# Router logits from the transposed, un-normalised residual, overlapped with the output projection; FFN norm split between GpSimd and ScalarE

A Trainium2 kernel in raw Bass, reviewed for correctness before it was run.

## The reference

~~~python
import jax, jax.numpy as jnp
from jax import lax
import numpy as np
D_MODEL = 1024
BATCH = 1
SEQ = 512
DEPTH = 1
MIX_WIDTH = D_MODEL
RET_HEADS = 4
RET_DK = MIX_WIDTH // 2 // RET_HEADS
RET_DV = MIX_WIDTH // 2 // RET_HEADS
RET_CHUNK = 128
ATT_HEADS = 4
ATT_DH = MIX_WIDTH // 2 // ATT_HEADS
DILATED_CONFIGS = ((128, 1), (512, 4), (2048, 16))
ATT_BLOCK = 128
ROPE_THETA = 10000.0
N_EXPERTS = 32
TOP_K = 4
D_EXPERT = D_MODEL
SWIGLU_LIMIT = 7.0
SWIGLU_ALPHA = 1.702
MOE_BLOCK = 128
NORM_EPS = 1e-5
IN_SIZES = (RET_HEADS * RET_DK, RET_HEADS * RET_DK, RET_HEADS * RET_DV, RET_HEADS * RET_DV,
            ATT_HEADS * ATT_DH, ATT_HEADS * ATT_DH, ATT_HEADS * ATT_DH)
D_IN = sum(IN_SIZES)
D_CAT = RET_HEADS * RET_DV + ATT_HEADS * ATT_DH
kernel_name = "hybrid_retention_dilated_moe_block"
def rms_norm(x, g):
    xf = x.astype(jnp.float32)
    y = xf * lax.rsqrt(jnp.mean(xf * xf, axis=-1, keepdims=True) + NORM_EPS)
    return (y * g.astype(jnp.float32)).astype(x.dtype)
def rotary(t, pos):
    dh = t.shape[-1]
    inv = ROPE_THETA ** (-jnp.arange(0, dh, 2, dtype=jnp.float32) / dh)
    ang = pos[:, None] * inv[None, :]
    cos = jnp.cos(ang)[None, :, None, :].astype(t.dtype)
    sin = jnp.sin(ang)[None, :, None, :].astype(t.dtype)
    t1, t2 = t[..., : dh // 2], t[..., dh // 2:]
    return jnp.concatenate([t1 * cos - t2 * sin, t1 * sin + t2 * cos], axis=-1)
def retention_chunkwise(q, k, v):
    B, S, H, Dk = q.shape
    Dv = v.shape[-1]
    C = RET_CHUNK
    N = S // C
    log_g = jnp.log1p(-(2.0 ** (-5.0 - jnp.arange(H, dtype=jnp.float32))))
    idx = jnp.arange(C, dtype=jnp.float32)
    diff = idx[:, None] - idx[None, :]
    intra_decay = jnp.where(diff[None] >= 0, jnp.exp(jnp.maximum(diff, 0.0)[None] * log_g[:, None, None]), 0.0)
    zeta = jnp.exp((C - 1 - idx)[None, :] * log_g[:, None])
    xi = jnp.exp((idx + 1)[None, :] * log_g[:, None])
    chunk_decay = jnp.exp(C * log_g)
    dt = q.dtype
    qc = q.reshape(B, N, C, H, Dk)
    kc = k.reshape(B, N, C, H, Dk)
    vc = v.reshape(B, N, C, H, Dv)
    s = jnp.einsum('bnihd,bnjhd->bnhij', qc, kc) * intra_decay.astype(dt)[None, None]
    intra = jnp.einsum('bnhij,bnjhe->bnihe', s, vc)
    kv = jnp.einsum('bnjhd,bnjhe,hj->nbhde', kc, vc, zeta.astype(dt))
    dec = chunk_decay.astype(dt)[None, :, None, None]
    def step(state, kv_n):
        return state * dec + kv_n, state
    _, state_prev = lax.scan(step, jnp.zeros((B, H, Dk, Dv), dt), kv)
    cross = jnp.einsum('bnihd,nbhde,hi->bnihe', qc, state_prev, xi.astype(dt))
    return (intra + cross).reshape(B, S, H, Dv)
def head_group_norm(o):
    of = o.astype(jnp.float32)
    mu = jnp.mean(of, axis=-1, keepdims=True)
    var = jnp.mean(jnp.square(of - mu), axis=-1, keepdims=True)
    return ((of - mu) * lax.rsqrt(var + NORM_EPS)).astype(o.dtype)
def dilated_branch(q, k, v, window, dilation):
    B, S, H, Dh = q.shape
    n_back = window // dilation
    L = S // dilation
    nb = -(-L // ATT_BLOCK)
    Lp = nb * ATT_BLOCK
    def to_sub(t):
        t = t.reshape(B, L, dilation, H, Dh).transpose(0, 2, 3, 1, 4)
        t = jnp.pad(t, ((0, 0), (0, 0), (0, 0), (0, Lp - L), (0, 0)))
        return t.reshape(B, dilation, H, nb, ATT_BLOCK, Dh)
    qs, ks, vs = to_sub(q), to_sub(k), to_sub(v)
    def with_prev(t):
        prev = jnp.concatenate([jnp.zeros_like(t[:, :, :, :1]), t[:, :, :, :-1]], axis=3)
        return jnp.concatenate([prev, t], axis=4)
    kk, vv = with_prev(ks), with_prev(vs)
    s = jnp.einsum('brhnqc,brhnkc->brhnqk', qs, kk).astype(jnp.float32)
    qi = jnp.arange(ATT_BLOCK)[:, None]
    kj = jnp.arange(2 * ATT_BLOCK)[None, :]
    dist = qi + ATT_BLOCK - kj
    band = (dist >= 0) & (dist <= n_back)
    blk = jnp.arange(nb)[:, None, None]
    valid = band[None] & ((kj[None] >= ATT_BLOCK) | (blk > 0))
    s = jnp.where(valid, s, -jnp.inf)
    m = jnp.max(s, axis=-1, keepdims=True)
    p = jnp.exp(s - m)
    den = jnp.sum(p, axis=-1, keepdims=True)
    o = jnp.einsum('brhnqk,brhnkc->brhnqc', p.astype(v.dtype), vv) / den.astype(v.dtype)
    lse = (m + jnp.log(den))[..., 0]
    o = o.reshape(B, dilation, H, Lp, Dh)[:, :, :, :L].transpose(0, 3, 1, 2, 4).reshape(B, S, H, Dh)
    lse = lse.reshape(B, dilation, H, Lp)[:, :, :, :L].transpose(0, 3, 1, 2).reshape(B, S, H)
    return o, lse
def dilated_mixture(q, k, v):
    outs, lses = [], []
    for window, dilation in DILATED_CONFIGS:
        o, lse = dilated_branch(q, k, v, window, dilation)
        outs.append(o)
        lses.append(lse)
    w = jax.nn.softmax(jnp.stack(lses, axis=0), axis=0)
    o = jnp.stack(outs, axis=0)
    return jnp.sum(w.astype(q.dtype)[..., None] * o, axis=0)
def hybrid_mixer(h, w_in, w_out, pos):
    B, S, _ = h.shape
    proj = h @ w_in
    offsets = list(np.cumsum(IN_SIZES)[:-1])
    rq, rk, rv, rg, aq, ak, av = jnp.split(proj, offsets, axis=-1)
    rq = rotary(rq.reshape(B, S, RET_HEADS, RET_DK), pos)
    rk = rotary(rk.reshape(B, S, RET_HEADS, RET_DK), pos) * (RET_DK ** -0.5)
    rv = rv.reshape(B, S, RET_HEADS, RET_DV)
    ret = head_group_norm(retention_chunkwise(rq, rk, rv)).reshape(B, S, RET_HEADS * RET_DV)
    ret = jax.nn.silu(rg) * ret
    aq = rotary(aq.reshape(B, S, ATT_HEADS, ATT_DH), pos) * (ATT_DH ** -0.5)
    ak = rotary(ak.reshape(B, S, ATT_HEADS, ATT_DH), pos)
    av = av.reshape(B, S, ATT_HEADS, ATT_DH)
    att = dilated_mixture(aq, ak, av).reshape(B, S, ATT_HEADS * ATT_DH)
    return jnp.concatenate([ret, att], axis=-1) @ w_out
def clamped_swiglu_expert(xb, w_gu, b_gu, w_dn, b_dn):
    gu = xb @ w_gu + b_gu
    x_glu, x_lin = gu[..., :D_EXPERT], gu[..., D_EXPERT:]
    x_glu = jnp.minimum(x_glu, SWIGLU_LIMIT)
    x_lin = jnp.clip(x_lin, -SWIGLU_LIMIT, SWIGLU_LIMIT)
    act = x_glu * jax.nn.sigmoid(SWIGLU_ALPHA * x_glu) * (x_lin + 1.0)
    return act @ w_dn + b_dn
def moe_ffn(h, w_router, b_router, w_gate_up, b_gate_up, w_down, b_down):
    B, S, D = h.shape
    T = B * S
    ht = h.reshape(T, D)
    logits = (ht @ w_router + b_router).astype(jnp.float32)
    top_val, top_idx = lax.top_k(logits, TOP_K)
    gates = jax.nn.softmax(top_val, axis=-1).astype(h.dtype)
    A = T * TOP_K
    e_flat = top_idx.reshape(A).astype(jnp.int32)
    g_flat = gates.reshape(A)
    tok_flat = jnp.arange(A, dtype=jnp.int32) // TOP_K
    order = jnp.argsort(e_flat, stable=True)
    e_sorted = e_flat[order]
    counts = jnp.bincount(e_flat, length=N_EXPERTS)
    padded = (counts + MOE_BLOCK - 1) // MOE_BLOCK * MOE_BLOCK
    start = jnp.cumsum(counts) - counts
    pend = jnp.cumsum(padded)
    pstart = pend - padded
    dest = pstart[e_sorted] + (jnp.arange(A, dtype=jnp.int32) - start[e_sorted])
    P = A + N_EXPERTS * MOE_BLOCK
    n_blk = P // MOE_BLOCK
    rows_tok = jnp.zeros((P,), jnp.int32).at[dest].set(tok_flat[order])
    rows_gate = jnp.zeros((P,), h.dtype).at[dest].set(g_flat[order])
    blk_expert = jnp.minimum(
        jnp.searchsorted(pend, jnp.arange(n_blk, dtype=jnp.int32) * MOE_BLOCK, side='right'),
        N_EXPERTS - 1).astype(jnp.int32)
    xb = ht[rows_tok].reshape(n_blk, MOE_BLOCK, D)
    def run_block(args):
        xblk, e = args
        return clamped_swiglu_expert(xblk, w_gate_up[e], b_gate_up[e], w_down[e], b_down[e])
    yb = lax.map(run_block, (xb, blk_expert)).reshape(P, D)
    y = jnp.zeros((T, D), h.dtype).at[rows_tok].add(yb * rows_gate[:, None])
    return y.reshape(B, S, D)
def setup_inputs(seed: int = 0) -> dict:
    key = jax.random.key(seed)
    ks = jax.random.split(key, 12)
    f32 = jnp.float32
    nrm = lambda k, shape, scale: jax.random.normal(k, shape, f32) * scale
    return {
        "x": nrm(ks[0], (BATCH, SEQ, D_MODEL), 1.0),
        "norm_mix_g": 1.0 + nrm(ks[1], (DEPTH, D_MODEL), 0.02),
        "w_in": nrm(ks[2], (DEPTH, D_MODEL, D_IN), D_MODEL ** -0.5),
        "w_out": nrm(ks[3], (DEPTH, D_CAT, D_MODEL), D_CAT ** -0.5),
        "norm_ffn_g": 1.0 + nrm(ks[4], (DEPTH, D_MODEL), 0.02),
        "w_router": nrm(ks[5], (DEPTH, D_MODEL, N_EXPERTS), D_MODEL ** -0.5),
        "b_router": nrm(ks[6], (DEPTH, N_EXPERTS), 0.01),
        "w_gate_up": nrm(ks[7], (DEPTH, N_EXPERTS, D_MODEL, 2 * D_EXPERT), D_MODEL ** -0.5),
        "b_gate_up": nrm(ks[8], (DEPTH, N_EXPERTS, 2 * D_EXPERT), 0.01),
        "w_down": nrm(ks[9], (DEPTH, N_EXPERTS, D_EXPERT, D_MODEL), D_EXPERT ** -0.5),
        "b_down": nrm(ks[10], (DEPTH, N_EXPERTS, D_MODEL), 0.01),
        "norm_final_g": 1.0 + nrm(ks[11], (D_MODEL,), 0.02),
    }
def reference(x, norm_mix_g, w_in, w_out, norm_ffn_g, w_router, b_router,
              w_gate_up, b_gate_up, w_down, b_down, norm_final_g):
    S = x.shape[1]
    pos = jnp.arange(S, dtype=jnp.float32)
    for l in range(DEPTH):
        x = x + hybrid_mixer(rms_norm(x, norm_mix_g[l]), w_in[l], w_out[l], pos)
        x = x + moe_ffn(rms_norm(x, norm_ffn_g[l]), w_router[l], b_router[l],
                        w_gate_up[l], b_gate_up[l], w_down[l], b_down[l])
    return rms_norm(x, norm_final_g)
_drawn_inputs = setup_inputs
def setup_inputs(seed=0):
    import zlib
    import numpy as np
    out = dict(_drawn_inputs(seed))
    spreads = {}
    factors = {'b_gate_up': 8.0, 'b_down': 8.0, 'norm_final_g': 2.828}
    for name, (base, spread) in spreads.items():
        noise = np.random.default_rng([zlib.crc32(name.encode()), seed]).standard_normal(out[name].shape)
        drawn = base * np.exp(spread * noise) if base else spread * noise
        out[name] = __import__('jax').numpy.asarray(drawn.astype(out[name].dtype))
    for name, factor in factors.items():
        out[name] = (out[name] * factor).astype(out[name].dtype)
    return out
~~~

## The kernel before

This version passed the check below.

Parts that the change does not touch are left out, as marked.

~~~python
import concourse.bass as bass
from concourse import mybir
import numpy as np
F32 = mybir.dt.float32
F32R = mybir.dt.float32r
U32 = mybir.dt.uint32
I32 = mybir.dt.int32
ALU = mybir.AluOpType
ACT = mybir.ActivationFunctionType
AX = mybir.AxisListType
P = 128
S = 512
D = 1024
NC = S // P
KD = D // P
H = 4
DH = 128
GW = H * DH
E = 32
TOPK = 4
EPS = 1e-5
LIMIT = 7.0
ALPHA = 1.702
SCALE = float(DH) ** -0.5
BIG_NEG = -1.0e30
KU = 4
UW = 512
UNIT = KU * UW
RAW = 4
SPLIT = 3
RQ, RK, RV, RG, AQ, AK, AV = range(7)
GROUPS = [AQ, AK, AV, RV, RQ, RK, RG]
NG = len(GROUPS)
RET = 8 * NG - 6
U_OUT = 2 * NG
U_MOE = U_OUT + 4
U_GU = 8
U_DN = 4
U_E = U_GU + U_DN
U_LOOP = U_MOE + U_GU
U_ALL = U_MOE + E * U_E
NOVER = 15
NBLK = S // P
C_ID = 0
C_TRI = C_ID + P
C_ONE = C_TRI + P
C_IOTA = C_ONE + P
C_TOK = C_IOTA + E
C_DEST = C_TOK + NC * TOPK
C_SEL = C_DEST + NC * TOPK
C_OVE = C_SEL + 40
C_OVC = C_OVE + 3 * E
C_NUM = C_OVC + 3 * E
C_SMALL = C_NUM + 16
M_COS = 0
M_SIN = M_COS + NC * DH
M_W = M_SIN + NC * DH
M_NEG = M_W + S
M_SMALL = M_NEG + S
# ... lines 60 to 97 left out
def build(nc, x, norm_mix_g, w_in, w_out, norm_ffn_g, w_router, b_router,
# ... lines 99 to 104 left out
    h_rows = nc.dram_tensor("h_rows", [S, D], F32).ap()
    table_d = nc.dram_tensor("slot_table", [S * E, 4], U32).ap()
    y_rows = nc.dram_tensor("y_rows", [S * TOPK, D], F32).ap()
# ... lines 108 to 125 left out
    K = 1024
# ... lines 127 to 136 left out
    prob, _ = place(area + 86 * K, "prob", [3, S])
    probT, _ = place(area + 92 * K, "probT", [S])
    mix, o = place(area + 94 * K, "mix", [M_SMALL])
    assert o <= nc.sbuf_usable_end, (o, nc.sbuf_usable_end)
    xn, _ = place(area + 32 * K, "xn", [NC, D])
    catT_hi, _ = place(area, "catT_hi", [KD, S], F32R)
    catT_lo, _ = place(area + 16 * K, "catT_lo", [KD, S], F32R)
    cat_ret, _ = place(area + 48 * K, "cat_ret", [NC, GW])
    st0, _ = place(area + 86 * K, "st0", [1280])
    st1, _ = place(area + 80 * K, "st1", [1280])
    decay23, _ = place(area + 94 * K, "decay23", [2, S])
    decay01, _ = place(area + 98 * K, "decay01", [2, S])
    hnT, _ = place(area, "hnT", [KD, S])
    hn, _ = place(area + 32 * K, "hn", [NC, D])
    g_row, _ = place(area + 64 * K, "g_row", [D])
    wr, o = place(area + 72 * K, "wr", [KD, E])
    br, o = place(o, "br", [E])
    logits, o = place(o, "logits", [NC, E])
    onehot, o = place(o, "onehot", [NC * TOPK, E])
    masks, o = place(o, "masks", [NC, E])
    prod, o = place(o, "prod", [NC * TOPK, E])
    top8, o = place(o, "top8", [NC, 8])
    idx8, o = place(o, "idx8", [NC, 8], U32)
    idxf, o = place(o, "idxf", [NC * TOPK])
    posk, o = place(o, "posk", [NC * TOPK])
    rowf, o = place(o, "rowf", [NC * TOPK])
    gates, o = place(o, "gates", [NC, TOPK])
    assert o <= area + 80 * K
    row_idx, o = place(area + 68 * K, "row_idx", [NC * TOPK], U32)
    rows, o = place(o, "rows", [NC * TOPK, 4], U32)
    counts, o = place(o, "counts", [E])
    ovf, o = place(o, "ovf", [3 * E])
    ovr, o = place(o, "ovr", [3 * E])
    ovt, o = place(o, "ovt", [3 * E])
    ov_out, o = place(o, "ov_out", [2, 16])
    assert o <= area + 72 * K
    ov_eq, _ = place(area + 80 * K, "ov_eq", [16, 3 * E])
    tab, _ = place(area + 16 * K, "tab", [NBLK * E, 4], U32)
    xT_hi, _ = place(area + 24 * K, "xT_hi", [KD, P], F32R)
    xT_lo, _ = place(area + 28 * K, "xT_lo", [KD, P], F32R)
    bias_raw, _ = place(area + 32 * K, "bias_raw", [3 * D])
    xg, _ = place(area + 48 * K, "xg", [D])
    act, _ = place(area + 52 * K, "act", [D])
    actT_hi, _ = place(area + 56 * K, "actT_hi", [KD, P], F32R)
    actT_lo, _ = place(area + 60 * K, "actT_lo", [KD, P], F32R)
    y, _ = place(area + 72 * K, "y", [D])
    glu, o = place(area + 76 * K, "glu", [UW])
    lin, o = place(o, "lin", [UW])
    bias, _ = place(area + 80 * K, "bias", [3 * D], F32R)
# ... lines 186 to 193 left out
    ps = nc.alloc_psum_tensor("ps", [P, 8, UW], F32)
    ident = cst[:, C_ID:C_ID + P]
    ones = cst[:, C_ONE:C_ONE + P]
    def sem(name):
        return nc.alloc_semaphore(name)
# ... lines 199 to 208 left out
    proj = sem("projected")
    drained_v, drained_s = sem("drained_by_vector"), sem("drained_by_scalar")
    rot_s, rot_tr, rot_out = sem("rotated"), sem("rot_transposed"), sem("rot_stored")
    a_score, a_max, a_exp, a_prob = sem("att_scores"), sem("att_max"), sem("att_exp"), sem("att_prob")
    a_tr, a_pT, a_pv, a_out = sem("att_transposed"), sem("att_probT"), sem("att_pv"), sem("att_out")
    dec01_in, dec23_in = sem("decay01_in"), sem("decay23_in")
    r_score, r_st, r_pv, r_copy = sem("ret_scores"), sem("ret_decayed"), sem("ret_pv"), sem("ret_copied")
    g_sig, g_use, g_gate, r_cat = sem("gate_sigmoid"), sem("gate_used"), sem("gate_ready"), sem("ret_ready")
    gn_var, gn_root = sem("group_variance"), sem("group_root")
    c_tr, c_hi, c_lo = sem("cat_transposed"), sem("cat_hi"), sem("cat_lo")
    x1_s = sem("residual_added")
    ffn_g_in, router_in = sem("ffn_gain_in"), sem("router_in")
    hn_s, hn_out, hn_tr, hnT_s = sem("hn_ready"), sem("hn_stored"), sem("hn_transposed"), sem("hnT_ready")
    logit_s, mask_s, pos_s = sem("logits_ready"), sem("masks_ready"), sem("positions_ready")
    top_s, gexp_s, rows_s, rows_out, tab_in = (sem("top_ready"), sem("gate_exp"), sem("rows_ready"),
                                               sem("rows_stored"), sem("table_in"))
    a_read, a_rden = sem("att_scores_read"), sem("att_row_sums")
    v_chain = sem("over_vector_chain")
    bias_in, bias_s, ov_s = sem("bias_in"), sem("bias_ready"), sem("overflow_listed")
    pool = sem("pool_chain")
    sel_gu_s, sel_dn_s = sem("select_gate_up"), sem("select_down")
    gathered, scattered = sem("gathered"), sem("scattered")
    x_tr, x_hi, x_lo = sem("tokens_transposed"), sem("tokens_hi"), sem("tokens_lo")
    glu_s, lin_s, gated_s, sig_s, act_s = (sem("glu_clamped"), sem("lin_clamped"), sem("gated"),
                                           sem("sigmoid_ready"), sem("act_ready"))
# ... lines 234 to 253 left out
    GU_COLS = [0, 2, 1, 3]
# ... lines 255 to 260 left out
            eng.wait_ge(used, 2 * g + 2)
    block = nc.Block()
    with block as block:
        @block.sync
        def _(sp):
            def load(n, i, source):
                if n >= RAW:
                    sp.wait_ge(lo_done, i * U_E + (n - RAW + 1))
                sp.dma_start(raw4(n % RAW), source).then_inc(raw_full[n % RAW], 16)
            for c in range(NC):
                sp.dma_start(x1[:, c, :], x[0, c * P:(c + 1) * P, :]).then_inc(x_in[c], 16)
            for n in range(U_LOOP):
                if n == U_MOE + RAW:
                    for c in range(NC):
                        sp.wait_ge(hn_s, c + 1)
                        sp.dma_start(h_rows[c * P:(c + 1) * P, :], hn[:, c, :]).then_inc(hn_out, 16)
                if n < U_MOE:
                    load(n, 0, mixer_source(n))
                else:
                    u = n - U_MOE
                    load(n, 0, wgu_v[:, 0, GU_COLS[u // 2], KU * (u % 2):KU * (u % 2) + KU, :])
            with sp.Fori(0, E - 1) as i:
                for u in range(U_E):
                    k0 = KU * (u % 2)
                    if u < U_GU:
# ... lines 286 to 294 left out
            with sp.If(total > 0):
                with sp.Fori(0, NOVER) as i:
                    with sp.If(i < total):
                        e = sp.value_load(ov_lists[0:1, 0, bass.ds(i, 1)], min_val=0, max_val=E - 1)
                        for u in range(U_E):
# ... lines 300 to 303 left out
                            else:
                                src = wdn_v[:, bass.ds(e, 1), (u - U_GU) // 2, k0:k0 + KU, :]
                            sp.dma_start(raw4(u % RAW), src.rearrange("p e k c -> p (e k) c")).then_inc(v_full[u % RAW], 16)
            sp.wait_ge(rows_done, 1)
            y_view = y_rows.rearrange("(c p k) d -> c p k d", p=P, k=TOPK)
            for c in range(NC):
                sp.dma_start(picked[c][:, :, :], y_view[c]).then_inc(picked_in[c], 16)
            for c in range(NC):
                sp.wait_ge(f_out, c + 1)
                sp.dma_start(out[0, c * P:(c + 1) * P, :], x1[:, c, :]).then_inc(stored, 16)
            sp.wait_ge(stored, 16 * NC)
        @block.gpsimd
        def _(pl):
            chain = [0]
            def link(ins):
                chain[0] += 1
                ins.then_inc(pool, 1)
                pl.wait_ge(pool, chain[0])
            pl.dma_start(table_d.rearrange("(p r) f -> p (r f)", p=P), empty_d).then_inc(table_empty, 16)
            pl.wait_ge(a_prob, NC * H)
            pl.dma_start(decay01[:, :, :], decay_d[:, 0:2 * S].rearrange("p (h m) -> p h m", h=2)).then_inc(dec01_in, 16)
            pl.wait_ge(rot_s, 16)
            pl.dma_start(decay23[:, :, :], decay_d[:, 2 * S:4 * S].rearrange("p (h m) -> p h m", h=2)).then_inc(dec23_in, 16)
            pl.wait_ge(c_tr, H)
            link(nc.gpsimd.memset(br[:, :], 0.0))
            with nc.allow_non_contiguous_dma(reason="rows of 128 bytes"):
                pl.dma_start(wr[:, :, :], w_router[0].rearrange("(k p) e -> p k e", p=P)).then_inc(router_in, 16)
                pl.dma_start(br[0:1, :], b_router[0:1, :]).then_inc(router_in, 16)
            pl.wait_ge(r_cat, H)
            pl.dma_start(g_row[:, :], norm_ffn_g[0:1, :].to_broadcast([P, D])).then_inc(ffn_g_in, 16)
            pl.wait_ge(c_tr, 2 * H)
            link(nc.gpsimd.memset(xg[:, :], 0.0))
            pl.wait_ge(hn_tr, KD)
            pl.wait_ge(hn_out, 16 * NC)
            link(nc.gpsimd.memset(bias[2 * E:P, :].bitcast(F32), 0.0))
            for r in (0, E):
                pl.dma_start(bias_raw[r:r + E, 0:2 * D], b_gate_up[0]).then_inc(bias_in, 16)
                pl.dma_start(bias_raw[r:r + E, 2 * D:3 * D], b_down[0]).then_inc(bias_in, 16)
            pl.dma_start(g_row[:, :], norm_final_g.rearrange("(o d) -> o d", o=1).to_broadcast([P, D])).then_inc(fin_g_in, 16)
            pl.wait_ge(table_empty, 16)
            pl.wait_ge(rows_s, 1)
            for j in range(NC * TOPK):
                pl.indirect_dma_start(out=table_d, out_offset=bass.IndirectOffsetOnAxis(ap=row_idx[:, j:j + 1], axis=0),
                                      in_=rows[:, j, :], in_offset=None).then_inc(rows_out, 16)
            pl.wait_ge(rows_out, 16 * NC * TOPK)
            pl.dma_start(tab[:, :, :].rearrange("p (b e) f -> p b (e f)", b=NBLK),
                         table_d.rearrange("(b p e) f -> p b (e f)", b=NBLK, p=P)).then_inc(tab_in, 16)
            pl.wait_ge(tab_in, 16)
            def gather(column, done):
                nc.gpsimd.tensor_copy(idx_gather[:, 0:1], tab[:, bass.ds(column, 1), 0])
                pl.drain()
                pl.indirect_dma_start(out=xg[:, :], out_offset=None, in_=h_rows,
                                      in_offset=bass.IndirectOffsetOnAxis(ap=idx_gather[:, 0:1], axis=0),
                                      bounds_check=S - 1, oob_is_err=False).then_inc(done, 16)
            def scatter(column, done):
                nc.gpsimd.tensor_copy(idx_scatter[:, 0:1], tab[:, bass.ds(column, 1), 1])
                pl.drain()
                pl.indirect_dma_start(out=y_rows, out_offset=bass.IndirectOffsetOnAxis(ap=idx_scatter[:, 0:1], axis=0),
                                      in_=y[:, :], in_offset=None,
                                      bounds_check=S * TOPK - 1, oob_is_err=False).then_inc(done, 16)
            def select(tile, column):
                return nc.gpsimd.tensor_copy(tile[:, :], cst[:, bass.ds(C_SEL + column, 1)].to_broadcast([P, P]))
# ... lines 366 to 405 left out
        def _(act_e):
            def hi(n, i=0):
                act_e.wait_ge(raw_full[n % RAW], i * (16 * U_E // RAW) + 16 * (n // RAW + 1))
                if n >= SPLIT:
                    act_e.wait_ge(used, i * U_E + (n - SPLIT + 1))
                nc.scalar.activation(whi[:, n % SPLIT, :], raw[:, n % RAW, :], ACT.Copy).then_inc(hi_done, 1)
            def store_rot(q):
                act_e.wait_ge(rot_tr, q + 1)
                dst = (qT, kT)[(q // NC) % 2]
                c = q % NC
                nc.scalar.activation(dst[:, :, c * P:(c + 1) * P],
                                     ps[:, 4 + q % 2, :].rearrange("p (h t) -> p h t", h=H), ACT.Copy).then_inc(rot_out, 1)
            act_e.dma_start(cst[:, :], small_d).then_inc(cst_in, 16)
            with nc.allow_non_contiguous_dma(reason="1024 gains, one for each feature, onto partitions"):
# ... lines 420 to 430 left out
            for j in range(KD):
                act_e.wait_ge(xT_tr, j + 1)
                nc.scalar.activation(hT_hi[:, j, :], ps[:, 4 + j % 4, :], ACT.Copy,
                                     scale=gmix[:, j:j + 1]).then_inc(hThi_s, 1)
            copied = {AV: avt, RG: rgt, RV: rvt}
            n_rot = 0
            for b in range(8 * NG):
# ... lines 438 to 441 left out
                if RET + 2 <= b < RET + 2 + H:
                    act_e.wait_ge(r_pv, b - RET - 1)
                    h = b - RET - 2
                    nc.scalar.activation(cat_ret[:, :, h * DH:(h + 1) * DH],
                                         ps[:, 7, :].rearrange("p (c d) -> p c d", c=NC), ACT.Copy).then_inc(r_copy, 1)
                if u == 1 and GROUPS[gi] in copied:
                    wait_bank(act_e, gi, c)
                    nc.scalar.activation(copied[GROUPS[gi]][:, c, :], ps[:, c, :], ACT.Copy).then_inc(drained_s, 1)
                if 24 <= b < 24 + NC * H:
                    j = b - 24
                    act_e.wait_ge(a_pv, j + 1)
                    act_e.wait_ge(a_rden, j + 1)
                    nc.scalar.activation(cat_att[:, j % NC, (j // NC) * DH:(j // NC + 1) * DH], ps[:, 7, 0:DH],
                                         ACT.Copy, scale=small[:, 7, j:j + 1]).then_inc(a_out, 1)
                if 20 <= b < 20 + NC * H:
                    j = b - 20
# ... lines 458 to 461 left out
                if 22 <= b < 22 + NC * H:
# ... lines 463 to 465 left out
                    if j:
                        act_e.wait_ge(a_pv, j)
                    nc.scalar.activation(probT[:, 0:kw], ps[:, 6, 0:kw], ACT.Copy).then_inc(a_pT, 1)
                if u == 1 and GROUPS[gi] == RG:
                    act_e.wait_ge(drained_s, 2 * NC + c + 1)
# ... lines 471 to 477 left out
                    n_rot += 1
            for h in range(H):
                act_e.wait_ge(c_tr, h + 1)
                nc.scalar.activation(catT_hi[:, H + h, :], ps[:, 6 + h % 2, :], ACT.Copy).then_inc(c_hi, 1)
            hi(16)
            act_e.wait_ge(gn_var, 1)
            nc.scalar.activation(small[:, 9, :], small[:, 8, :], ACT.Sqrt).then_inc(gn_root, 1)
            for h in range(H):
                act_e.wait_ge(c_tr, H + h + 1)
                nc.scalar.activation(catT_hi[:, h, :], ps[:, 4 + h % 2, :], ACT.Copy).then_inc(c_hi, 1)
            hi(17)
            hi(18)
            hi(19)
            for c in range(NC):
                act_e.wait_ge(x1_s, NC + c + 1)
                nc.scalar.activation(hn[:, c, :], x1[:, c, :], ACT.Square,
                                     accum_out=small[:, 0, c:c + 1]).then_inc(sq, 1)
            act_e.wait_ge(var_s, 2)
            nc.scalar.activation(small[:, 2, 0:NC], small[:, 1, 0:NC], ACT.Sqrt).then_inc(root_s, 1)
            hi(20)
            for j in range(KD):
                act_e.wait_ge(hn_tr, j + 1)
                nc.scalar.activation(hnT[:, j, :], ps[:, 4 + j % 4, :], ACT.Copy).then_inc(hnT_s, 1)
            act_e.wait_ge(top_s, 1)
            nc.scalar.activation(gates[:, :, :], gates[:, :, :], ACT.Exp).then_inc(gexp_s, 1)
            def sigmoid(hn0, i=0):
                act_e.wait_ge(glu_s, i * 2 + (hn0 + 1))
                if hn0 > 0:
                    act_e.wait_ge(act_s, i * 2 + hn0)
                nc.scalar.activation(sig[:, :], glu[:, :], ACT.Sigmoid, scale=ALPHA).then_inc(sig_s, 1)
            def tokens_hi(e, i=0):
                act_e.wait_ge(x_tr, i + (e + 1))
                nc.scalar.activation(xT_hi[:, :, :].rearrange("p k t -> p (k t)"),
                                     ps[:, 6:8, :].rearrange("p b t -> p (b t)"), ACT.Copy).then_inc(x_hi, 1)
            def features_hi(e, i=0):
                act_e.wait_ge(act_tr, i + (e + 1))
                nc.scalar.activation(actT_hi[:, :, :].rearrange("p k t -> p (k t)"),
                                     ps[:, 6:8, :].rearrange("p b t -> p (b t)"), ACT.Copy).then_inc(aT_hi, 1)
            def gated_rows(column, frees, units):
                act_e.wait_ge(used, units)
                act_e.wait_ge(y_free, frees)
                nc.scalar.activation(y[:, :], ps[:, 4:6, :].rearrange("p b t -> p (b t)"), ACT.Copy,
                                     scale=tab[:, bass.ds(column, 1), 2].bitcast(F32)).then_inc(y_s, 1)
            act_e.sem_inc(y_s, 1)
            act_e.wait_ge(tab_in, 16)
# ... lines 523 to 548 left out
            with act_e.If(total > 0):
                with act_e.Fori(0, NOVER) as i:
                    with act_e.If(i < total):
                        column = act_e.value_load(ov_lists[0:1, 1, bass.ds(i, 1)], min_val=0, max_val=NBLK * E - 1)
                        for half in range(2):
                            act_e.wait_ge(v_mid, i * 2 + (half + 1))
                            nc.scalar.activation(sig[:, :], glu[:, :], ACT.Sigmoid, scale=ALPHA).then_inc(v_sig, 1)
                        act_e.wait_ge(v_free, i * U_E + (RAW + U_E))
                        nc.scalar.activation(y[:, :], ps[:, 4:6, :].rearrange("p b t -> p (b t)"), ACT.Copy,
                                             scale=tab[:, bass.ds(column, 1), 2].bitcast(F32)).then_inc(v_y, 1)
            for c in range(NC):
                act_e.wait_ge(f_sum, c + 1)
# ... lines 561 to 565 left out
        def _(v):
            chain = [0]
            def link(ins):
                chain[0] += 1
                ins.then_inc(dve, 1)
                v.wait_ge(dve, chain[0])
            def lo(n, i=0):
                v.wait_ge(hi_done, i * U_E + (n + 1))
                nc.vector.tensor_tensor(wlo[:, n % SPLIT, :], raw[:, n % RAW, :],
# ... lines 575 to 581 left out
            v.wait_ge(sq, NC)
            nc.vector.tensor_scalar(small[:, 1, 0:NC], small[:, 0, 0:NC], 1.0 / D, EPS, ALU.mult, ALU.add).then_inc(var_s, 1)
            v.wait_ge(var_s, 1)
            v.wait_ge(root_s, 1)
            inverse_root(small[:, 1, 0:NC], small[:, 2, 0:NC], small[:, 3, 0:NC], small[:, 13, 0:NC])
            for c in range(NC):
                nc.vector.tensor_scalar(xn[:, c, :], x1[:, c, :], small[:, 3, c:c + 1], None, ALU.mult).then_inc(xn_s, 1)
            lo(0)
            lo(1)
# ... lines 591 to 616 left out
            def decayed(h):
                v.wait_ge(r_score, h + 1)
                v.wait_ge(*((dec01_in, 16) if h < 2 else (dec23_in, 16)))
                if h == 0:
                    v.wait_ge(a_tr, NC * H)
# ... lines 622 to 633 left out
            def head_stats(h):
                v.wait_ge(r_copy, h + 1)
                for c in range(NC):
                    last = nc.vector.bn_stats(stats6[:, h * NC + c, :], cat_ret[:, c, h * DH:(h + 1) * DH])
# ... lines 638 to 643 left out
            for b in range(8 * NG):
# ... lines 645 to 652 left out
                if 21 <= b < 21 + NC * H:
# ... lines 654 to 656 left out
                    nc.vector.tensor_tensor_reduce(out=prob[:, j % 3, 0:kw], in0=prob[:, j % 3, 0:kw],
                                                   in1=mix[:, M_W + S - kw:M_W + S], scale=1.0, scalar=0.0, op0=ALU.mult,
                                                   op1=ALU.add, accum_out=small[:, 6, j:j + 1]).then_inc(a_prob, 1)
                    v.wait_ge(a_prob, j + 1)
                    nc.vector.reciprocal(small[:, 7, j:j + 1], small[:, 6, j:j + 1]).then_inc(a_rden, 1)
                if 20 <= b < 20 + NC * H:
# ... lines 663 to 671 left out
                    v.wait_ge(a_read, j + 1)
                    nc.vector.tensor_scalar(small[:, 5, j:j + 1], small[:, 4, j:j + 1], -SCALE, None, ALU.mult).then_inc(a_max, 1)
                if u == 1 and GROUPS[gi] in (AQ, AK, RQ, RK):
                    rotate(n_rot, b)
                    n_rot += 1
                if u == 1 and GROUPS[gi] == RG:
                    v.wait_ge(g_sig, c + 1)
                    nc.vector.tensor_tensor(rgt[:, c, :], rgt[:, c, :], probT[:, :], ALU.mult).then_inc(g_use, 1)
            head_stats(H - 1)
            for h in range(H):
# ... lines 682 to 684 left out
            nc.vector.tensor_copy(small[:, 14, :], mv[:, :, 0])
            nc.vector.tensor_scalar(small[:, 8, :], mv[:, :, 1], EPS, None, ALU.add).then_inc(gn_var, 1)
            v.wait_ge(gn_var, 1)
            v.wait_ge(gn_root, 1)
            inverse_root(small[:, 8, :], small[:, 9, :], small[:, 15, :], small[:, 13, :])
            v.wait_ge(g_use, NC)
            for h in range(H):
                for c in range(NC):
                    piece = cat_ret[:, c, h * DH:(h + 1) * DH]
                    last = nc.vector.tensor_scalar(piece, piece, small[:, 14, 4 * h + c:4 * h + c + 1],
                                                   small[:, 15, 4 * h + c:4 * h + c + 1], ALU.subtract, ALU.mult)
                link(last)
                piece = cat_ret[:, :, h * DH:(h + 1) * DH]
                nc.vector.tensor_tensor(piece, piece, rgt[:, :, h * DH:(h + 1) * DH], ALU.mult).then_inc(r_cat, 1)
            lo(16)
            for h in range(H):
                v.wait_ge(c_hi, H + h + 1)
                nc.vector.tensor_tensor(catT_lo[:, h, :], ps[:, 4 + h % 2, :], catT_hi[:, h, :].bitcast(F32),
                                        ALU.subtract).then_inc(c_lo, 1)
            lo(17)
            def residual(g):
                for c in range(NC):
                    wait_bank(v, NG + g, c)
                    piece = x1[:, c, g * UW:(g + 1) * UW]
                    nc.vector.tensor_tensor(piece, piece, ps[:, c, :], ALU.add).then_inc(x1_s, 1)
            residual(0)
            lo(18)
            lo(19)
            residual(1)
            v.wait_ge(sq, 2 * NC)
            nc.vector.tensor_scalar(small[:, 1, 0:NC], small[:, 0, 0:NC], 1.0 / D, EPS, ALU.mult, ALU.add).then_inc(var_s, 1)
            v.wait_ge(var_s, 2)
            v.wait_ge(root_s, 2)
            inverse_root(small[:, 1, 0:NC], small[:, 2, 0:NC], small[:, 3, 0:NC], small[:, 13, 0:NC])
            v.wait_ge(ffn_g_in, 16)
            v.wait_ge(x1_s, 2 * NC)
            for c in range(NC):
                nc.vector.scalar_tensor_tensor(out=hn[:, c, :], in0=x1[:, c, :], scalar=small[:, 3, c:c + 1],
                                               in1=g_row[:, :], op0=ALU.mult, op1=ALU.mult).then_inc(hn_s, 1)
            lo(20)
            v.wait_ge(logit_s, 1)
            link(nc.vector.tensor_copy(logits[:, :, :].rearrange("p c e -> p (c e)"), ps[:, 0, 0:NC * E]))
            for c in range(NC):
                last = nc.vector.max(out=top8[:, c, :], in_=logits[:, c, :])
            link(last)
            for c in range(NC):
                last = nc.vector.max_index(out=idx8[:, c, :], in_max=top8[:, c, :], in_values=logits[:, c, :])
            nc.vector.tensor_tensor(gates[:, :, :], top8[:, :, 0:TOPK], top8[:, :, 0:1].to_broadcast([P, NC, TOPK]),
                                    ALU.subtract).then_inc(top_s, 1)
            link(last)
            link(nc.vector.tensor_copy(idxf[:, :].rearrange("p (c k) -> p c k", c=NC), idx8[:, :, 0:TOPK]))
            link(nc.vector.tensor_tensor(onehot[:, :, :], cst[:, C_IOTA:C_IOTA + E].unsqueeze(1).to_broadcast([P, NC * TOPK, E]),
                                         idxf[:, :].unsqueeze(2).to_broadcast([P, NC * TOPK, E]), ALU.is_equal))
            nc.vector.tensor_reduce(out=masks[:, :, :], in_=onehot[:, :, :].rearrange("p (c k) e -> p c e k", c=NC),
                                    op=ALU.add, axis=AX.X).then_inc(mask_s, 1)
            v.wait_ge(gexp_s, 1)
            link(nc.vector.reduce_sum(small[:, 1, 0:NC], gates[:, :, :], axis=AX.X))
# ... lines 742 to 764 left out
            nc.vector.tensor_copy(ov_total[0:1, 0:1], ovr[0:1, 3 * E - 1:3 * E])
            wide = [1, 16, 3 * E]
            link(nc.vector.tensor_tensor(ov_eq[0:1, :, :], ovr[0:1, :].unsqueeze(1).to_broadcast(wide),
                                         cst[0:1, C_NUM:C_NUM + 16].unsqueeze(2).to_broadcast(wide), ALU.is_equal))
            link(nc.vector.tensor_tensor(ov_eq[0:1, :, :], ov_eq[0:1, :, :], ovf[0:1, :].unsqueeze(1).to_broadcast(wide), ALU.mult))
            for k, col in ((0, C_OVE), (1, C_OVC)):
                for r in range(16):
                    last = nc.vector.tensor_tensor_reduce(out=ovt[0:1, :], in0=ov_eq[0:1, r, :], in1=cst[0:1, col:col + 3 * E],
                                                          scale=1.0, scalar=0.0, op0=ALU.mult, op1=ALU.add,
                                                          accum_out=ov_out[0:1, k, r:r + 1])
                    link(last)
            nc.vector.tensor_copy(ov_lists[0:1, :, :], ov_out[0:1, :, :]).then_inc(ov_s, 1)
            v.wait_ge(bias_in, 64)
            link(nc.vector.tensor_copy(bias[0:2 * E, :], bias_raw[0:2 * E, :]))
            nc.vector.tensor_tensor(bias[E:2 * E, :], bias_raw[E:2 * E, :], bias[E:2 * E, :].bitcast(F32),
                                    ALU.subtract).then_inc(bias_s, 1)
            def gate(hn0, units, i=0):
                half = hn0 % 2
                v.wait_ge(used, units)
                if hn0 > 0:
                    v.wait_ge(act_s, i * 2 + hn0)
                nc.vector.tensor_scalar(glu[:, :], ps[:, 2 * half, :], LIMIT, None, ALU.min).then_inc(glu_s, 1)
                nc.vector.tensor_scalar(lin[:, :], ps[:, 2 * half + 1, :], LIMIT, -LIMIT, ALU.min, ALU.max).then_inc(lin_s, 1)
                v.wait_ge(lin_s, i * 2 + (hn0 + 1))
                v.wait_ge(glu_s, i * 2 + (hn0 + 1))
                nc.vector.scalar_tensor_tensor(out=lin[:, :], in0=lin[:, :], scalar=1.0, in1=glu[:, :], op0=ALU.add,
                                               op1=ALU.mult).then_inc(gated_s, 1)
            def activated(hn0, i=0):
                half = hn0 % 2
                v.wait_ge(gated_s, i * 2 + (hn0 + 1))
                v.wait_ge(sig_s, i * 2 + (hn0 + 1))
                nc.vector.tensor_tensor(act[:, half * UW:(half + 1) * UW], lin[:, :], sig[:, :], ALU.mult).then_inc(act_s, 1)
            def tokens_lo(e, i=0):
                v.wait_ge(x_hi, i + (e + 1))
# ... lines 799 to 840 left out
            with v.If(total > 0):
                with v.Fori(0, NOVER) as i:
                    with v.If(i < total):
# ... lines 844 to 846 left out
                        for half in range(2):
                            v.wait_ge(v_act, i * 2 + (half + 1))
                            v.wait_ge(v_free, i * U_E + (RAW + 4 * (half + 1)))
                            nc.vector.tensor_scalar(glu[:, :], ps[:, 2 * half, :], LIMIT, None, ALU.min).then_inc(v_mid, 1)
                            nc.vector.tensor_scalar(lin[:, :], ps[:, 2 * half + 1, :], LIMIT, -LIMIT, ALU.min,
# ... lines 852 to 854 left out
                            nc.vector.scalar_tensor_tensor(out=lin[:, :], in0=lin[:, :], scalar=1.0, in1=glu[:, :],
                                                           op0=ALU.add, op1=ALU.mult).then_inc(v_chain, 1)
                            v.wait_ge(v_chain, i * 4 + (2 * half + 2))
                            v.wait_ge(v_sig, i * 2 + (half + 1))
                            nc.vector.tensor_tensor(act[:, half * UW:(half + 1) * UW], lin[:, :], sig[:, :],
                                                    ALU.mult).then_inc(v_act, 1)
                        v.wait_ge(v_tr, i * 2 + 2)
                        nc.vector.tensor_copy(actT32[:, :, :].rearrange("p k t -> p (k t)"),
# ... lines 863 to 885 left out
        def _(pe):
# ... lines 887 to 976 left out
            def ret_values(h):
# ... lines 978 to 981 left out
                else:
                    pe.wait_ge(r_copy, h)
                st = (st0, st1)[h % 2]
                for qc in range(NC):
# ... lines 986 to 1009 left out
            def transpose_cat(q):
# ... lines 1011 to 1016 left out
                if q == 1:
                    pe.wait_ge(r_copy, H)
                if q >= H:
                    pe.wait_ge(r_cat, q - H + 1)
                h = q % H
                for c in range(NC):
                    last = nc.tensor.transpose(ps[:, bank, c * P:(c + 1) * P], src[:, c, h * DH:(h + 1) * DH], ident)
                last.then_inc(c_tr, 1)
            for q in range(H):
                transpose_cat(q)
            def out_project(n, c):
                g, part = divmod(n - U_OUT, 2)
                if c == 0:
# ... lines 1030 to 1032 left out
                if part == 0 and g == 1:
                    pe.wait_ge(x1_s, c + 1)
                if c == 0:
                    pe.wait_ge(c_lo, H if (part == 0) else 2 * H)
                for k in range(KU):
                    kk = KU * (1 - part) + k
                    w_hi_ap, w_lo_ap = unit_part(n, k)
                    last = three(ps[:, c, :], catT_hi[:, kk, c * P:(c + 1) * P], catT_lo[:, kk, c * P:(c + 1) * P],
                                 w_hi_ap, w_lo_ap, part == 0 and k == 0, part == 1 and k == KU - 1)
                finish(last, part == 1, c == NC - 1)
            for c in range(NC):
                out_project(U_OUT, c)
            for q in range(H, 2 * H):
                transpose_cat(q)
            for n in range(U_OUT + 1, U_MOE):
                for c in range(NC):
                    out_project(n, c)
            for j in range(KD):
                if j == 0:
                    pe.wait_ge(hn_s, NC)
                if j < 4:
                    pe.wait_ge(r_copy, H)
                else:
                    pe.wait_ge(hnT_s, j - 3)
                for c in range(NC):
                    last = nc.tensor.transpose(ps[:, 4 + j % 4, c * P:(c + 1) * P], hn[:, c, j * P:(j + 1) * P], ident)
                last.then_inc(hn_tr, 1)
            pe.wait_ge(hnT_s, KD)
            pe.wait_ge(router_in, 32)
            pe.wait_ge(x1_s, 2 * NC)
            for c in range(NC):
                o = ps[:, 0, c * E:(c + 1) * E]
                mm(o, ones, br[:, :], start=True, stop=False)
                for j in range(KD):
                    last = mm(o, hnT[:, j, c * P:(c + 1) * P], wr[:, j, :], start=False, stop=(j == KD - 1))
            last.then_inc(logit_s, 1)
            pe.wait_ge(mask_s, 1)
            tri = cst[:, C_TRI:C_TRI + P]
            for c in range(NC):
                o = ps[:, 1, c * E:(c + 1) * E]
                for cc in range(c):
                    mm(o, ones, masks[:, cc, :], start=(cc == 0), stop=False)
                mm(o, tri, masks[:, c, :], start=(c == 0), stop=True)
            for c in range(NC):
                last = mm(ps[:, 2, 0:E], ones, masks[:, c, :], start=(c == 0), stop=(c == NC - 1))
            last.then_inc(pos_s, 1)
            def tokens(e, i=0):
                pe.wait_ge(gathered, i * 16 + 16 * (e + 1))
# ... lines 1081 to 1134 left out
            with pe.If(total > 0):
                with pe.Fori(0, NOVER) as i:
                    with pe.If(i < total):
                        def whole_matrix(q, bank, b0, x_t):
                            mm(ps[:, bank, :], sel_gu[:, :], bias[:, b0:b0 + UW], start=True, stop=False)
                            for u in range(2 * q, 2 * q + 2):
                                pe.wait_ge(v_full[u % RAW], i * (16 * U_E // RAW) + 16 * (u // RAW + 1))
                                for k in range(KU):
                                    kk = KU * (u % 2) + k
# ... lines 1144 to 1161 left out
_INS = ["x", "norm_mix_g", "w_in", "w_out", "norm_ffn_g", "w_router", "b_router",
        "w_gate_up", "b_gate_up", "w_down", "b_down", "norm_final_g"]
def kernel(**inputs):
# ... lines 1165 to 1170 left out
    for name in _INS:
        a = _np.ascontiguousarray(inputs[name])
        arrays[f"in_{name}"] = a
        args.append(nc.dram_tensor(f"in_{name}", a.shape, _mybir.dt.from_np(a.dtype), kind="ExternalInput").ap())
    out = nc.dram_tensor("out", (1, S, D), F32, kind="ExternalOutput").ap()
# ... lines 1176 to 1179 left out
~~~

## The change

The router used to wait for the whole FFN norm, then for eight transposes of `hn`, then for all its matmuls. This version folds the FFN gain into the router weights. It transposes each half row of the residual `x1` as soon as it is added and accumulates the logits in two PSUM banks between the pieces of the output projection. The reciprocal RMS and the router bias are applied to the small logits at the end. The normalised rows for the expert gather are built beside this, with the gain on GpSimd and the row scale on ScalarE, and leave for DRAM two weight units later.

~~~diff
--- before.py
+++ after.py
@@ -145,12 +145,13 @@
     st0, _ = place(area + 86 * K, "st0", [1280])
     st1, _ = place(area + 80 * K, "st1", [1280])
     decay23, _ = place(area + 94 * K, "decay23", [2, S])
     decay01, _ = place(area + 98 * K, "decay01", [2, S])
-    hnT, _ = place(area, "hnT", [KD, S])
+    rT, _ = place(area + 48 * K, "rT", [KD, S])
     hn, _ = place(area + 32 * K, "hn", [NC, D])
     g_row, _ = place(area + 64 * K, "g_row", [D])
     wr, o = place(area + 72 * K, "wr", [KD, E])
+    gffn, o = place(o, "gffn", [KD])
     br, o = place(o, "br", [E])
     logits, o = place(o, "logits", [NC, E])
     onehot, o = place(o, "onehot", [NC * TOPK, E])
     masks, o = place(o, "masks", [NC, E])
@@ -169,8 +170,9 @@
     ovr, o = place(o, "ovr", [3 * E])
     ovt, o = place(o, "ovt", [3 * E])
     ov_out, o = place(o, "ov_out", [2, 16])
     assert o <= area + 72 * K
+    squares, _ = place(area + 88 * K, "squares", [D])
     ov_eq, _ = place(area + 80 * K, "ov_eq", [16, 3 * E])
     tab, _ = place(area + 16 * K, "tab", [NBLK * E, 4], U32)
     xT_hi, _ = place(area + 24 * K, "xT_hi", [KD, P], F32R)
     xT_lo, _ = place(area + 28 * K, "xT_lo", [KD, P], F32R)
@@ -217,9 +219,10 @@
     gn_var, gn_root = sem("group_variance"), sem("group_root")
     c_tr, c_hi, c_lo = sem("cat_transposed"), sem("cat_hi"), sem("cat_lo")
     x1_s = sem("residual_added")
     ffn_g_in, router_in = sem("ffn_gain_in"), sem("router_in")
-    hn_s, hn_out, hn_tr, hnT_s = sem("hn_ready"), sem("hn_stored"), sem("hn_transposed"), sem("hnT_ready")
+    hn_s, hn_out, hn_gain = sem("hn_ready"), sem("hn_stored"), sem("hn_times_gain")
+    r_tr, rT_s, wr_s = sem("residual_transposed"), sem("rT_ready"), sem("router_weights_ready")
     logit_s, mask_s, pos_s = sem("logits_ready"), sem("masks_ready"), sem("positions_ready")
     top_s, gexp_s, rows_s, rows_out, tab_in = (sem("top_ready"), sem("gate_exp"), sem("rows_ready"),
                                                sem("rows_stored"), sem("table_in"))
     a_read, a_rden = sem("att_scores_read"), sem("att_row_sums")
@@ -269,9 +272,9 @@
                 sp.dma_start(raw4(n % RAW), source).then_inc(raw_full[n % RAW], 16)
             for c in range(NC):
                 sp.dma_start(x1[:, c, :], x[0, c * P:(c + 1) * P, :]).then_inc(x_in[c], 16)
             for n in range(U_LOOP):
-                if n == U_MOE + RAW:
+                if n == U_MOE + RAW + 2:
                     for c in range(NC):
                         sp.wait_ge(hn_s, c + 1)
                         sp.dma_start(h_rows[c * P:(c + 1) * P, :], hn[:, c, :]).then_inc(hn_out, 16)
                 if n < U_MOE:
@@ -324,17 +327,20 @@
             pl.dma_start(decay01[:, :, :], decay_d[:, 0:2 * S].rearrange("p (h m) -> p h m", h=2)).then_inc(dec01_in, 16)
             pl.wait_ge(rot_s, 16)
             pl.dma_start(decay23[:, :, :], decay_d[:, 2 * S:4 * S].rearrange("p (h m) -> p h m", h=2)).then_inc(dec23_in, 16)
             pl.wait_ge(c_tr, H)
-            link(nc.gpsimd.memset(br[:, :], 0.0))
-            with nc.allow_non_contiguous_dma(reason="rows of 128 bytes"):
+            with nc.allow_non_contiguous_dma(reason="rows of 128 bytes, and 1024 gains onto partitions"):
                 pl.dma_start(wr[:, :, :], w_router[0].rearrange("(k p) e -> p k e", p=P)).then_inc(router_in, 16)
-                pl.dma_start(br[0:1, :], b_router[0:1, :]).then_inc(router_in, 16)
+                pl.dma_start(gffn[:, :], norm_ffn_g[0].rearrange("(k p) -> p k", p=P)).then_inc(router_in, 16)
+                pl.dma_start(br[:, :], b_router[0:1, :].to_broadcast([P, E])).then_inc(router_in, 16)
             pl.wait_ge(r_cat, H)
             pl.dma_start(g_row[:, :], norm_ffn_g[0:1, :].to_broadcast([P, D])).then_inc(ffn_g_in, 16)
-            pl.wait_ge(c_tr, 2 * H)
+            pl.wait_ge(ffn_g_in, 16)
+            for c in range(NC):
+                pl.wait_ge(x1_s, NC + c + 1)
+                nc.gpsimd.tensor_tensor(hn[:, c, :], x1[:, c, :], g_row[:, :], ALU.mult).then_inc(hn_gain, 1)
+            pl.wait_ge(logit_s, 2)
             link(nc.gpsimd.memset(xg[:, :], 0.0))
-            pl.wait_ge(hn_tr, KD)
             pl.wait_ge(hn_out, 16 * NC)
             link(nc.gpsimd.memset(bias[2 * E:P, :].bitcast(F32), 0.0))
             for r in (0, E):
                 pl.dma_start(bias_raw[r:r + E, 0:2 * D], b_gate_up[0]).then_inc(bias_in, 16)
@@ -486,19 +492,28 @@
                 act_e.wait_ge(c_tr, H + h + 1)
                 nc.scalar.activation(catT_hi[:, h, :], ps[:, 4 + h % 2, :], ACT.Copy).then_inc(c_hi, 1)
             hi(17)
             hi(18)
+            def store_residual(t):
+                g, c = divmod(t, NC)
+                act_e.wait_ge(r_tr, t + 1)
+                nc.scalar.activation(rT[:, 4 * g:4 * g + 4, c * P:(c + 1) * P],
+                                     ps[:, 4 + t % 2, :].rearrange("p (j t) -> p j t", j=4), ACT.Copy).then_inc(rT_s, 1)
+            for t in range(NC):
+                store_residual(t)
             hi(19)
             for c in range(NC):
                 act_e.wait_ge(x1_s, NC + c + 1)
-                nc.scalar.activation(hn[:, c, :], x1[:, c, :], ACT.Square,
+                nc.scalar.activation(squares[:, :], x1[:, c, :], ACT.Square,
                                      accum_out=small[:, 0, c:c + 1]).then_inc(sq, 1)
+                store_residual(NC + c)
             act_e.wait_ge(var_s, 2)
             nc.scalar.activation(small[:, 2, 0:NC], small[:, 1, 0:NC], ACT.Sqrt).then_inc(root_s, 1)
+            act_e.wait_ge(rstd_s, 1)
+            for c in range(NC):
+                act_e.wait_ge(hn_gain, c + 1)
+                nc.scalar.activation(hn[:, c, :], hn[:, c, :], ACT.Copy, scale=small[:, 3, c:c + 1]).then_inc(hn_s, 1)
             hi(20)
-            for j in range(KD):
-                act_e.wait_ge(hn_tr, j + 1)
-                nc.scalar.activation(hnT[:, j, :], ps[:, 4 + j % 4, :], ACT.Copy).then_inc(hnT_s, 1)
             act_e.wait_ge(top_s, 1)
             nc.scalar.activation(gates[:, :, :], gates[:, :, :], ACT.Exp).then_inc(gexp_s, 1)
             def sigmoid(hn0, i=0):
                 act_e.wait_ge(glu_s, i * 2 + (hn0 + 1))
@@ -701,30 +716,35 @@
                 v.wait_ge(c_hi, H + h + 1)
                 nc.vector.tensor_tensor(catT_lo[:, h, :], ps[:, 4 + h % 2, :], catT_hi[:, h, :].bitcast(F32),
                                         ALU.subtract).then_inc(c_lo, 1)
             lo(17)
+            v.wait_ge(router_in, 48)
+            nc.vector.tensor_tensor(wr[:, :, :], wr[:, :, :], gffn[:, :].unsqueeze(2).to_broadcast([P, KD, E]),
+                                    ALU.mult).then_inc(wr_s, 1)
             def residual(g):
                 for c in range(NC):
                     wait_bank(v, NG + g, c)
                     piece = x1[:, c, g * UW:(g + 1) * UW]
                     nc.vector.tensor_tensor(piece, piece, ps[:, c, :], ALU.add).then_inc(x1_s, 1)
             residual(0)
             lo(18)
             lo(19)
+            v.wait_ge(logit_s, 1)
+            link(nc.vector.tensor_copy(logits[:, :, :].rearrange("p c e -> p (c e)"), ps[:, 6, 0:NC * E]))
             residual(1)
             v.wait_ge(sq, 2 * NC)
             nc.vector.tensor_scalar(small[:, 1, 0:NC], small[:, 0, 0:NC], 1.0 / D, EPS, ALU.mult, ALU.add).then_inc(var_s, 1)
             v.wait_ge(var_s, 2)
             v.wait_ge(root_s, 2)
             inverse_root(small[:, 1, 0:NC], small[:, 2, 0:NC], small[:, 3, 0:NC], small[:, 13, 0:NC])
-            v.wait_ge(ffn_g_in, 16)
-            v.wait_ge(x1_s, 2 * NC)
-            for c in range(NC):
-                nc.vector.scalar_tensor_tensor(out=hn[:, c, :], in0=x1[:, c, :], scalar=small[:, 3, c:c + 1],
-                                               in1=g_row[:, :], op0=ALU.mult, op1=ALU.mult).then_inc(hn_s, 1)
-            lo(20)
-            v.wait_ge(logit_s, 1)
-            link(nc.vector.tensor_copy(logits[:, :, :].rearrange("p c e -> p (c e)"), ps[:, 0, 0:NC * E]))
+            v.sem_inc(rstd_s, 1)
+            v.wait_ge(logit_s, 2)
+            flat = logits[:, :, :].rearrange("p c e -> p (c e)")
+            link(nc.vector.tensor_tensor(flat, flat, ps[:, 7, 0:NC * E], ALU.add))
+            for c in range(NC):
+                last = nc.vector.scalar_tensor_tensor(out=logits[:, c, :], in0=logits[:, c, :],
+                                                      scalar=small[:, 3, c:c + 1], in1=br[:, :], op0=ALU.mult, op1=ALU.add)
+            link(last)
             for c in range(NC):
                 last = nc.vector.max(out=top8[:, c, :], in_=logits[:, c, :])
             link(last)
             for c in range(NC):
@@ -773,8 +793,9 @@
                                                           scale=1.0, scalar=0.0, op0=ALU.mult, op1=ALU.add,
                                                           accum_out=ov_out[0:1, k, r:r + 1])
                     link(last)
             nc.vector.tensor_copy(ov_lists[0:1, :, :], ov_out[0:1, :, :]).then_inc(ov_s, 1)
+            lo(20)
             v.wait_ge(bias_in, 64)
             link(nc.vector.tensor_copy(bias[0:2 * E, :], bias_raw[0:2 * E, :]))
             nc.vector.tensor_tensor(bias[E:2 * E, :], bias_raw[E:2 * E, :], bias[E:2 * E, :].bitcast(F32),
                                     ALU.subtract).then_inc(bias_s, 1)
@@ -1043,30 +1064,43 @@
             for c in range(NC):
                 out_project(U_OUT, c)
             for q in range(H, 2 * H):
                 transpose_cat(q)
-            for n in range(U_OUT + 1, U_MOE):
-                for c in range(NC):
-                    out_project(n, c)
-            for j in range(KD):
-                if j == 0:
-                    pe.wait_ge(hn_s, NC)
-                if j < 4:
-                    pe.wait_ge(r_copy, H)
-                else:
-                    pe.wait_ge(hnT_s, j - 3)
-                for c in range(NC):
-                    last = nc.tensor.transpose(ps[:, 4 + j % 4, c * P:(c + 1) * P], hn[:, c, j * P:(j + 1) * P], ident)
-                last.then_inc(hn_tr, 1)
-            pe.wait_ge(hnT_s, KD)
-            pe.wait_ge(router_in, 32)
-            pe.wait_ge(x1_s, 2 * NC)
-            for c in range(NC):
-                o = ps[:, 0, c * E:(c + 1) * E]
-                mm(o, ones, br[:, :], start=True, stop=False)
-                for j in range(KD):
-                    last = mm(o, hnT[:, j, c * P:(c + 1) * P], wr[:, j, :], start=False, stop=(j == KD - 1))
-            last.then_inc(logit_s, 1)
+            def transpose_residual(t):
+                g, c = divmod(t, NC)
+                pe.wait_ge(x1_s, t + 1)
+                if t >= 2:
+                    pe.wait_ge(rT_s, t - 1)
+                for j in range(4):
+                    d = (4 * g + j) * P
+                    last = nc.tensor.transpose(ps[:, 4 + t % 2, j * P:(j + 1) * P], x1[:, c, d:d + P], ident)
+                last.then_inc(r_tr, 1)
+            def route(t):
+                g, c = divmod(t, NC)
+                pe.wait_ge(rT_s, t + 1)
+                if t == 0:
+                    pe.wait_ge(wr_s, 1)
+                for j in range(4 * g, 4 * g + 4):
+                    last = mm(ps[:, 6 + g, c * E:(c + 1) * E], rT[:, j, c * P:(c + 1) * P], wr[:, j, :],
+                              start=(j == 4 * g), stop=(j == 4 * g + 3))
+                if c == NC - 1:
+                    last.then_inc(logit_s, 1)
+            for c in range(NC):
+                out_project(U_OUT + 1, c)
+            for c in range(NC):
+                out_project(U_OUT + 2, c)
+                transpose_residual(c)
+                if c:
+                    route(c - 1)
+            for c in range(NC):
+                out_project(U_OUT + 3, c)
+                if c:
+                    transpose_residual(NC + c - 1)
+                if c != 1:
+                    route(NC - 1 if c == 0 else NC + c - 2)
+            transpose_residual(2 * NC - 1)
+            route(2 * NC - 2)
+            route(2 * NC - 1)
             pe.wait_ge(mask_s, 1)
             tri = cst[:, C_TRI:C_TRI + P]
             for c in range(NC):
                 o = ps[:, 1, c * E:(c + 1) * E]
~~~

## The check

The check is the build for the chip, then a run in the instruction-level simulator with its race detector on. The run must end, and the outputs must be finite and agree with the reference within bounds. The ways it can end:

A. it passes
B. a data race: two accesses to the same memory (SBUF, PSUM or DRAM) that nothing orders, a PSUM bank conflict among them
C. a semaphore race: a wait that different increments can meet, or an increment or clear that is not ordered with a wait and can change what the wait sees
D. deadlock or hang: instructions wait on each other for ever, whether the build finds the cycle, the simulator stops, or the run times out
E. NaN or inf turns up in an output or on the way
F. wrong values: finite, but they differ from the reference by more than the check allows
G. a read of memory that was never written or still holds another tile's data, or an access out of bounds
H. the build refuses the kernel: no space, an operand or instruction that the hardware rules do not allow, or a check of the builder such as low-precision accumulation
I. the chip stops the program with an error

## The review, before the run

**Algebra and layout.** `gffn[p,k]` and `wr[p,k,e]` share the `(k p)` split, so `wr*gffn` is g·W. `rT[:, j, c*P:(c+1)*P]` receives the transpose of `x1[:, c, j*P:]`. The logits are (bank 6 + bank 7)·rstd + `br`, which matches the reference. `br` is now broadcast to all partitions, so its dropped memset is not missed.

**PE progress.**
- `out_project(U_OUT+1)` waits for `c_lo` 2H, so banks 4 to 7 are free of cat reads before `transpose_residual(0)`.
- `transpose_residual(c)` needs `x1_s` c+1, which `residual(0)` gives. `route(0)` needs `wr_s`, which comes before `residual(0)` on VectorE.
- `logit_s` reaches 1 after `out_project(17,0)`. VectorE waits for it before `residual(1)`, and PE needs `x1_s` 5 only after `out_project(17,1)`. No cycle.
- `lo(19)` needs `hi(19)`. That needs `r_tr` 4 and `used` 17, both reached in unit 16.
- At t=4..7, ScalarE's Square needs `x1_s` t+1 and its store needs `r_tr` t+1. PE needs `rT_s` t-1 before it reuses a bank. All close.

**SP.** Load 23 needs `lo(19)`. The `hn` stores now stand at n=24, inside `range(26)`. Load 24 needs `lo(20)`, which needs `hi(20)` after the `hn` scaling. Neither needs load 24.

**PSUM.** Transposes alternate banks 4 and 5 under `rT_s`. Routes use bank 6, then bank 7. Each logit group closes before the next start in its bank, so clearing the written bits (the Trainium skill, "PSUM — Partial Sum Buffer") loses no partial sum. VectorE reads bank 6 only after all its groups, while PE has moved to bank 7.

**SBUF reuse.**
- `rT` (48–64K) covers `cat_ret`. ScalarE has seen `c_tr` 2H before its first store. `xg`'s memset waits for `logit_s` 2, after the last read of `rT`.
- `hn` goes GpSimd, `hn_gain`, ScalarE, `hn_s`, SP, `hn_out`. The overwrites by `bias_raw` and the final `g_row` load follow `hn_out` 64.
- `squares` (88–92K) covers `st0` and `prob`, finished before `r_copy`. `bias` covers it later, behind `hn_out` or VectorE's `sq` wait.
- `rT` stores are strided beside PE reads of other token blocks, with disjoint bytes. The earlier kernel already did this with `cat_ret` heads.

**Counts.** `router_in` gets three increments of 16 and one wait for 48. `hn_gain` and `hn_s` reach 4, `rT_s` and `r_tr` 8, `logit_s` 2. `rstd_s` gets one `v.sem_inc`. First-norm code reads `small[:, 3]` directly after `inverse_root`, which implies that helper ends in a linked wait. The definition of `rstd_s` is not in the shown lines and has to be in an omitted one.

**Least trusted place.** The four Squares now write one `squares[:, :]`; before, each had its own `hn[:, c, :]`. Before Square c=1, ScalarE waits only for `x1_s` 6 and `r_tr` 5, and neither follows the completion of Square c=0. This is a write after write on one engine with no semaphore.

ScalarE's queue is strict FIFO and nothing reads the scratch, so the values cannot suffer. The risk is that the detector demands a completion wait even here. The older code links every `ovt` write in its reduce loop, which hints at such a rule. It also has redundant waits, such as `glu_s` after `lin_s`, so plain caution explains it too. The measured same-engine hazard in the Trainium skill ("VectorE: DVE Perf Modes") is read after write, and every new one of those is linked: the `logits` steps.

**Numerics.** Plain fp32 matmuls as before. Adding two half sums and scaling afterwards changes only rounding, so a top-4 flip needs a near tie.

Chances: A 0.54, B 0.32, C 0.02, D 0.04, E 0.01, F 0.02, G 0.02, H 0.03, I 0.00.

Forecast: A.

## The result

The version failed with a data race.

~~~text
RaceCondition: Single-core race (core 0)
WRITE(squares_106) without proper synchronization with prior op WRITE(squares_106) which is Activation instruction #134, but this WRITE is only synchronized with Activation instructions through #133.
Prior Instruction I-1050 : ACT Activation wait:S[residual_added]>=5 out=[dt.float32@squares_106_set:[[1024, 128], [1, 1024]], dt.float32@small_55_set:[[256, 128], [1, 1]]] in=[dt.float32@x1_52_set:[[4096, 128], [1, 1024]], 0, 1, 0] func=ActivationFunctionType.Square  update:S[squares]++1
Current Instruction I-1054 : ACT Activation wait:S[residual_added]>=6 out=[dt.float32@squares_106_set:[[1024, 128], [1, 1024]], dt.float32@small_55_set+1:[[256, 128], [1, 1]]] in=[dt.float32@x1_52_set+1024:[[4096, 128], [1, 1024]], 0, 1, 0] func=ActivationFunctionType.Square  update:S[squares]++1
~~~

## The repair

A later version passed the same check. Against the failing version:

~~~diff
--- before.py
+++ after.py
@@ -497,18 +497,20 @@
                 g, c = divmod(t, NC)
                 act_e.wait_ge(r_tr, t + 1)
                 nc.scalar.activation(rT[:, 4 * g:4 * g + 4, c * P:(c + 1) * P],
                                      ps[:, 4 + t % 2, :].rearrange("p (j t) -> p j t", j=4), ACT.Copy).then_inc(rT_s, 1)
             for t in range(NC):
                 store_residual(t)
             hi(19)
             for c in range(NC):
                 act_e.wait_ge(x1_s, NC + c + 1)
+                if c:
+                    act_e.wait_ge(sq, NC + c)
                 nc.scalar.activation(squares[:, :], x1[:, c, :], ACT.Square,
                                      accum_out=small[:, 0, c:c + 1]).then_inc(sq, 1)
                 store_residual(NC + c)
             act_e.wait_ge(var_s, 2)
             nc.scalar.activation(small[:, 2, 0:NC], small[:, 1, 0:NC], ACT.Sqrt).then_inc(root_s, 1)
             act_e.wait_ge(rstd_s, 1)
             for c in range(NC):
                 act_e.wait_ge(hn_gain, c + 1)
                 nc.scalar.activation(hn[:, c, :], hn[:, c, :], ACT.Copy, scale=small[:, 3, c:c + 1]).then_inc(hn_s, 1)
~~~

## Why

The cause is the new scratch output of the sum of squares:

`nc.scalar.activation(squares[:, :], x1[:, c, :], ACT.Square,`

Before the change the same loop wrote `hn[:, c, :]`, a different row for each `c`, so its four writes never met. The change gives `hn[:, c, :]` to GpSimd, released by the same `x1_s` value (`NC + c + 1`), so the discarded squares needed another home. They got one row of `D` values, placed by `place(area + 88 * K, "squares", [D])`. All four trips now write the same bytes. The sums do not meet, because `accum_out=small[:, 0, c:c + 1]` moves with `c`.

The two instructions can be tied to trips. With `NC` = 4 the Square waits for `x1_s` at 4 + c + 1. I-1050 waits for `residual_added` at 5 and reads `x1` at offset 0, which is c = 0. I-1054 waits for 6, reads at +1024 and accumulates into `small` at +1, which is c = 1.

Before the second write, ScalarE waits for two things.

- `store_residual(4)` waits for `r_tr` at 5. PE signals that after `transpose_residual(4)`, which itself waits for `x1_s` at 5 and `rT_s` at 3; `route(3)`, ahead of it on PE, waits for `rT_s` at 4. Those `rT_s` values come from activations before `hi(19)`.
- Square 1 waits for `x1_s` at 6. VectorE reaches that in `residual(1)`, after `lo(19)`, and `lo(19)` waits for `hi_done` at 20, the completion of `hi(19)`.

The furthest ScalarE work known to be complete is therefore `hi(19)`, the last activation ahead of Square 0 in the code. That fits the tool's count: Square 0 is Activation instruction #134, and the later write is synchronized only through #133. Reading #133 as `hi(19)` is an inference from code order.

By the same count the later trips lacked the order too. Square 2 waits for `x1_s` 7 and follows `r_tr` 6, which reaches back to `rT_s` 4, before any Square. Square 3 has behind it `route(4)`, which waits for `rT_s` 5. That covers Square 0 but not Squares 1 and 2. The tool's message names only the first pair.

The repair adds two lines:

`if c:`
`act_e.wait_ge(sq, NC + c)`

Each Square increments `sq` on completion. The first norm left it at 4, as `v.wait_ge(sq, NC)` there shows, so after Squares 0 to c-1 it stands at 4 + c. The wait is for exactly the preceding Square, and its increment comes earlier on the same engine, so no cycle can arise. This cures the fault as the checker defines it: the two writes are now truly ordered by a completion.

The repair contains nothing else. The rest of the change therefore stands as written and passed the check: the transposes between projection pieces, the two logit banks, the GpSimd gain, `rstd_s` and the delayed `hn` stores.

Four scratch rows should also remove the overlap (not run). The runs do not show what the added wait costs in time.

## On a chip

Probably only the checker objects: no shown line reads `squares`, each sum goes to its own column of `small`, and the Trainium skill ("PSUM — Partial Sum Buffer") calls ScalarE's queue strict FIFO, so whichever write landed last would leave only dead bytes. This rests on the code and that page; no run on a chip is shown.

## The review in hindsight

The review found the exact place and the exact missing order: "ScalarE waits only for `x1_s` 6 and `r_tr` 5, and neither follows the completion of Square c=0". It still forecast A, with B at 0.32.

The wrong step was to discount its own best evidence: "The older code links every `ovt` write in its reduce loop, which hints at such a rule", followed by "plain caution explains it too". That loop is the same pattern. `tensor_tensor_reduce` writes `out=ovt[0:1, :]` every time, no shown line reads `ovt`, and `accum_out=ov_out[0:1, k, r:r + 1]` is a new column each time. The inputs are not changed inside the loop, so the repeated write of `ovt` is the one conflict `link(last)` can be ordering between passes.

The redundant `glu_s` wait said nothing about a write after a write. What was missing was a search of the passing code for one unlinked rewrite of the same bytes by ScalarE or VectorE; such a line would have been evidence for A.

The argument that "the values cannot suffer" answers a different question, since the check fails on an unordered pair whether or not anyone reads the bytes.

## What to carry to other kernels

When a discarded output moves from per-trip rows to one shared scratch tile, count it as a write after write on every trip after the first. The race detector wanted a completion wait even between two instructions of one in-order engine, on bytes that nobody reads. Trace which completions of that engine the next trip's waits reach back to; of this engine's work, a wait on another engine's semaphore covers only what that engine had waited for, directly or through other engines, before its increment. The passing repair waits for the previous trip's own increment.
